# A change to a kernel

A Trainium2 kernel in raw Bass. Each change is traced through the code before it is run; then its result is given, and at the end why.

## The inputs

From the reference program:

~~~python
D_MODEL = 1024
BATCH = 1
SEQ = 256
DEPTH = 2
HEAD_DIM = 64
ATT_WIDTH = D_MODEL // 2
ATT_HEADS = ATT_WIDTH // HEAD_DIM
SG_WIDTH = D_MODEL // 4
SG_GROUPS = 4
SG_GROUP_DIM = SG_WIDTH // SG_GROUPS
CONV_WIDTH = D_MODEL // 4
MIX_WIDTH = ATT_WIDTH + SG_WIDTH + CONV_WIDTH
Q_OFF = 0
K_OFF = Q_OFF + ATT_WIDTH
V_OFF = K_OFF + ATT_WIDTH
SGU_OFF = V_OFF + ATT_WIDTH
SGV_OFF = SGU_OFF + SG_WIDTH
CA_OFF = SGV_OFF + SG_WIDTH
CG_OFF = CA_OFF + CONV_WIDTH
IN_COLS = CG_OFF + CONV_WIDTH
MOBA_BLOCK = 256
MOBA_TOPK = 3
Q_CHUNK = 128
SG_CHUNK = 128
CONV_TAPS = 31
ROPE_THETA = 10000.0
N_EXPERTS = 16
N_EXPERT_GROUPS = 4
EXPERTS_PER_GROUP = N_EXPERTS // N_EXPERT_GROUPS
TOP_K = 2
D_EXPERT = D_MODEL // 2
LN_EPS = 1e-5
NEG = -1e30
DEEPNORM_ALPHA = (2.0 * DEPTH) ** 0.25
DEEPNORM_BETA = (8.0 * DEPTH) ** -0.25
kernel_name = "hymba_moba_gmlp_conformer_grouped_moe"
_drawn_inputs = setup_inputs
def setup_inputs(seed: int = 0) -> dict:
    key = jax.random.key(seed)
    ks = jax.random.split(key, 24)
    f32 = jnp.float32
    nrm = lambda k, shape, sc: jax.random.normal(k, shape, f32) * sc
    gain = lambda k, shape: 1.0 + 0.02 * jax.random.normal(k, shape, f32)
    return {
        "x": jax.random.normal(ks[0], (BATCH, SEQ, D_MODEL), f32),
        "ln_in_g": gain(ks[1], (D_MODEL,)),
        "ln_in_b": nrm(ks[2], (D_MODEL,), 0.02),
        "w_in": nrm(ks[3], (DEPTH, D_MODEL, IN_COLS), D_MODEL ** -0.5),
        "w_out": nrm(ks[4], (DEPTH, MIX_WIDTH, D_MODEL), MIX_WIDTH ** -0.5 * DEEPNORM_BETA),
        "sg_ln_g": gain(ks[5], (DEPTH, SG_WIDTH)),
        "sg_ln_b": nrm(ks[6], (DEPTH, SG_WIDTH), 0.02),
        "sg_w": nrm(ks[7], (DEPTH, SG_GROUPS, SG_CHUNK, SG_CHUNK), SG_CHUNK ** -0.5),
        "sg_b": gain(ks[8], (DEPTH, SG_GROUPS, SG_CHUNK)),
        "conv_w": nrm(ks[9], (DEPTH, CONV_TAPS, CONV_WIDTH), CONV_TAPS ** -0.5),
        "conv_b": nrm(ks[10], (DEPTH, CONV_WIDTH), 0.02),
        "conv_ln_g": gain(ks[11], (DEPTH, CONV_WIDTH)),
        "conv_ln_b": nrm(ks[12], (DEPTH, CONV_WIDTH), 0.02),
        "ln_mix_g": gain(ks[13], (DEPTH, D_MODEL)),
        "ln_mix_b": nrm(ks[14], (DEPTH, D_MODEL), 0.02),
        "w_router": nrm(ks[15], (D_MODEL, N_EXPERTS), D_MODEL ** -0.5),
        "router_bias": nrm(ks[16], (N_EXPERTS,), 0.01),
        "w_gate": nrm(ks[17], (DEPTH, N_EXPERTS, D_MODEL, D_EXPERT), D_MODEL ** -0.5),
        "w_up": nrm(ks[18], (DEPTH, N_EXPERTS, D_MODEL, D_EXPERT), D_MODEL ** -0.5),
        "w_down": nrm(ks[19], (DEPTH, N_EXPERTS, D_EXPERT, D_MODEL), D_EXPERT ** -0.5 * DEEPNORM_BETA),
        "ln_ffn_g": gain(ks[20], (DEPTH, D_MODEL)),
        "ln_ffn_b": nrm(ks[21], (DEPTH, D_MODEL), 0.02),
    }
def setup_inputs(seed=0):
    import zlib
    import numpy as np
    out = dict(_drawn_inputs(seed))
    spreads = {}
    factors = {'sg_ln_g': 14.596,
     'sg_ln_b': 17.202,
     'sg_b': 4.627,
     'conv_b': 3.012,
     'conv_ln_g': 4.413,
     'conv_ln_b': 8.0}
    for name, (base, spread) in spreads.items():
        noise = np.random.default_rng([zlib.crc32(name.encode()), seed]).standard_normal(out[name].shape)
        drawn = base * np.exp(spread * noise) if base else spread * noise
        out[name] = __import__('jax').numpy.asarray(drawn.astype(out[name].dtype))
    for name, factor in factors.items():
        out[name] = (out[name] * factor).astype(out[name].dtype)
    return out
~~~

## The kernel

This version passes the check below. Parts that the changes do not touch are left out, as marked.

~~~python
import math
from contextlib import ExitStack
import numpy as np
import concourse.bass as bass
from concourse import mybir
ALU = mybir.AluOpType
ACT = mybir.ActivationFunctionType
AX_X = mybir.AxisListType.X
AX_XY = mybir.AxisListType.XY
F32 = mybir.dt.float32
BF16 = mybir.dt.bfloat16
I32 = mybir.dt.int32
F32R = mybir.dt.float32r
P = 128
SEQ = 256
TB = SEQ // P
D = 1024
KC = D // P
DEPTH = 2
HD = 64
HEADS = 8
ATT = HEADS * HD
SG = 256
GROUPS = 4
CV = 256
CB = CV // P
TAPS = 31
PAD = TAPS - 1
EXPERTS = 16
EGROUPS = 4
PER_GROUP = EXPERTS // EGROUPS
DE = 512
FC = DE // P
PAIRS = EXPERTS // 2
SLOTS = 64
ROUNDS = SEQ // SLOTS
EPS = 1e-5
NEG = -1e30
ALPHA = (2.0 * DEPTH) ** 0.25
SCALE = HD ** -0.5
BANK = 512
STRIP = 32
UNIT = 4096
RING = 9
MORE_RING = 3
SLABS = 5 + 2
PAIR_UNITS = 6
LAYER_UNITS = SLABS + PAIR_UNITS * PAIRS
EXTRAS = (RING, RING + 1)
EARLY = 3072
RING_UNITS = LAYER_UNITS - len(EXTRAS)
LOAD_ORDER = (0, 3, 4, 5, 1, 2) + tuple(range(6, PAIR_UNITS * PAIRS))
SLAB_COLS = [2048, 0, 512, 1536, 1024]
GROUP = 2
TURNS = GROUP * PAIR_UNITS // MORE_RING
ITERS = PAIRS // GROUP
assert GROUP * PAIR_UNITS % MORE_RING == 0
# ... lines 58 to 64 stand in the diff
ACT_COLUMNS = ((0, 0), (0, 1), (1, 0), (1, 1), (0, 2), (1, 2), (0, 3), (1, 3))
DVE_COLUMNS = ((0, 4), (0, 5), (0, 6), (1, 4), (1, 5), (0, 7), (1, 6), (1, 7))
SLAB_CHUNKS = (0, 1, 4, 5, 2, 6, 3, 7)
COMB_BANKS, LAST_COMB_BANKS = ((7, 4, 3, 0), (7, 4, 3, 1)), (7, 4, 2, 3)
TURNED = 4 * TB
TR_ACT, TR_DVE = TURNED + 4, TURNED + 1
LAST_TURN_BANK = 7
SCORE_BANKS = (5, 0)
TIE = -2e-38
T_WRT = 0
T_COS = T_WRT + KC * STRIP
T_SIN, T_IOTA, T_TIE, T_ID, T_FOLD = T_COS + 64, T_COS + 128, T_COS + 192, T_COS + 208, T_COS + 336
COL_NORMS = 2 * DEPTH
T_COL = T_FOLD + EXPERTS
T_TAPS = T_COL + COL_NORMS * 2 * KC
T_SGB = T_TAPS + CB * (DEPTH * TAPS + DEPTH)
T_BIAS = T_SGB + DEPTH * GROUPS
T_ROWS = T_BIAS + EXPERTS
T_COLS = T_ROWS + TB
ROUTER_COLS = DEPTH * KC * STRIP
OUT_CHUNKS = [4, 5, 6, 7, 0, 1, 2, 3]
SPLITS = 6
SPLITS_AHEAD = 3
IN_AHEAD = (9, 15)
IN_CHUNKS = 4 * KC
LATE = 3 * KC + KC // 2
LN_TILES = 4 * TB
SLAB_PIECES = 4
W_PIECES = SLAB_PIECES + 2 * KC
def small_table(ln_in_g, ln_in_b, conv_w, conv_b, sg_b, ln_mix_g, ln_mix_b, w_router, router_bias, ln_ffn_g, ln_ffn_b):
    t = np.zeros((P, T_COLS), np.float32)
    half = HD // 2
    inv = (10000.0 ** (-np.arange(half, dtype=np.float64) / half)).astype(np.float32)
    ang = np.arange(SEQ, dtype=np.float32)[:, None] * inv[None, :]
    for b in range(TB):
        t[:, T_COS + b * half:T_COS + (b + 1) * half] = np.cos(ang[b * P:(b + 1) * P].astype(np.float64))
        t[:, T_SIN + b * half:T_SIN + (b + 1) * half] = np.sin(ang[b * P:(b + 1) * P].astype(np.float64))
    place = np.arange(SLOTS)
    t[:, T_IOTA + 8 * (place % 8) + (place // 8 + 2 * (place % 8 // 2)) % 8] = 1 + place
    t[:, T_TIE:T_TIE + 16] = np.where(np.arange(4)[None, :] < np.arange(4)[:, None], TIE, 0.0).reshape(-1)
    r = np.arange(P)
    t[:, T_ID:T_ID + P] = r[:, None] == r[None, :]
    t[:, T_FOLD:T_FOLD + EXPERTS] = r[:, None] % STRIP == np.arange(EXPERTS)[None, :]
    t[:, T_WRT:T_COS].reshape(P, KC, STRIP)[:, :, 0:EXPERTS] = w_router.reshape(KC, P, EXPERTS).transpose(1, 0, 2)
    cols = t[:, T_COL:T_TAPS].reshape(P, COL_NORMS, 2, KC)
    norms = [(ln_in_g, ln_in_b)]
    for l in range(DEPTH):
        norms += [(ln_mix_g[l], ln_mix_b[l]), (ln_ffn_g[l], ln_ffn_b[l])]
    for n in range(COL_NORMS):
        for i in range(2):
            cols[:, n, i, :] = norms[n][i].reshape(KC, P).T
    taps = t[:, T_TAPS:T_SGB].reshape(P, CB, DEPTH * TAPS + DEPTH)
    taps[:, :, 0:DEPTH * TAPS] = conv_w.reshape(DEPTH * TAPS, CB, P).transpose(2, 1, 0)
    taps[:, :, DEPTH * TAPS:] = conv_b.reshape(DEPTH, CB, P).transpose(2, 1, 0)
    t[:, T_SGB:T_BIAS] = sg_b.reshape(DEPTH * GROUPS, P).T
    t[:, T_BIAS:T_ROWS] = router_bias[None, :]
    t[:, T_ROWS:T_COLS] = r[:, None] + P * np.arange(TB)[None, :] - SEQ
    return t
def order_table():
    r = np.arange(P)
    t = np.zeros((P, 3 * P), np.float32)
    t[:, 0:P] = r[:, None] < r[None, :]
    t[:, 2 * P:3 * P] = np.where(r[None, :] > r[:, None], np.float32(NEG), np.float32(0))
    return t
def weight_units(w_in, w_out, w_gate, w_up, w_down):
    units = np.empty((DEPTH, LAYER_UNITS, P, UNIT), np.float32)
    for l in range(DEPTH):
# ... lines 132 to 138 left out
        pairs = units[l, SLABS:].reshape(PAIRS, PAIR_UNITS, P, UNIT)
        gate_up = np.stack((w_gate[l], w_up[l])).reshape(2, PAIRS, 2, 4, 2, P, DE)
        pairs[:, 0:4] = gate_up.transpose(1, 3, 5, 4, 0, 2, 6).reshape(PAIRS, 4, P, UNIT)
        down = w_down[l].reshape(PAIRS, 2, FC, P, 2, BANK)
        pairs[:, 4:6] = down.transpose(0, 4, 3, 2, 1, 5).reshape(PAIRS, 2, P, UNIT)
    return units
def trunk(nc, x, units, small_cols, order_cols, ln_rows, branch_rows, sgw_cols, out):
    with ExitStack() as ctx:
# ... lines 147 to 150 left out
        bank = [ctx.enter_context(nc.psum_tensor(f"bank{i}", [P, BANK], F32)) for i in range(8)]
# ... lines 152 to 257 left out
        xe_pair = [nc.alloc_sbuf_tensor_at(f"xe_pair{i}", [P, KC, P], F32, offset=xT_at + 4 * KC * P * i) for i in range(2)]
# ... lines 259 to 285 left out
        rows_landed = sem("rows_landed")
# ... lines 287 to 371 left out
        main_sems = moe_sems("moe")
        for name in ("mark", "row_of", "rows_turned"):
            main_sems[name] = sem(f"moe_{name}")
        passes = []
        for l in range(DEPTH):
            m = Pass("main", used, landed, l * RING_UNITS + SLABS, l * LAYER_UNITS + SLABS, l * PAIRS, 1)
            m.s = main_sems
# ... lines 379 to 405 left out
        def _(sp):
# ... lines 407 to 444 left out
            for l in range(DEPTH):
# ... lines 446 to 456 left out
                with sp.If(n > SLOTS):
                    sp.wait_ge(used, (l + 1) * LAYER_UNITS)
                    sp.wait_ge(main.s["comb"], 4 * PAIRS * (l + 1))
# ... lines 460 to 465 left out
                    sp.wait_ge(more.used, MORE_RING + (ROUNDS - 1) * PAIRS * PAIR_UNITS)
# ... lines 467 to 474 left out
        def _(pe):
# ... lines 476 to 542 left out
                    w_hi = in_high(l, i)[:, :]
                    w_lo = in_low(l, i)
                    for k, (x, w) in enumerate(((xi_hi[l], w_hi), (xi_lo[l], w_hi), (xi_hi[l], w_lo))):
                        mm = pe.matmul(dst[:, :], x[:, c, b * P:(b + 1) * P], w,
                                       start=c == 0 and k == 0, stop=c == KC - 1 and k == 2)
                        if b == TB - 1 and k == 1:
                            mm.then_inc(in_chunk_used, 1)
                if last:
                    mm.then_inc(used, 1)
                return mm
            def experts(l, ps, pairs, rnd, it):
                s = ps.s
                pairs_before = rnd * PAIRS + it * GROUP
                groups_before = rnd * ITERS + it
                def nth(name, j, k=1, per=1):
                    pe.wait_ge(s[name], pairs_before * per + ((ps.pair0 + j) * per + k))
                def wait_pick(b):
                    pe.wait_ge(s["pick"], (l if ps.main else groups_before) * TB + (b + 1))
                def wait_xe(j, k):
                    if ps.main:
                        pe.wait_ge(s["xe"], (l * PAIRS + j) * KC + k)
                    else:
                        pe.wait_ge(s["xe"], groups_before * KC + k)
                def landed_unit(k):
                    if ps.main and k in EXTRAS:
                        i = EXTRAS.index(k)
                        pe.wait_ge(extra_landed[i], 16 * (2 - i) * (l + 1))
                        return extra[i][:, :]
                    n = ring_unit(l, k) if ps.main else k
                    at = n % ps.ring
                    turns = rnd * (ITERS * TURNS * 16) + it * (TURNS * 16)
                    pe.wait_ge(ps.landed[at], turns + 16 * (n // ps.ring + 1))
                    return ring[:, at, :]
                def first_pair():
                    for b in range(TB):
                        wait_pick(b)
                    for c in range(KC):
                        for b in range(TB):
                            mm = pe.matmul(bank[FIRST_BANKS[c // 2]][:, c % 2 * P:(c % 2 + 1) * P],
                                           normal[:, b, c * P:(c + 1) * P], first_pick[:, b, :],
                                           start=b == 0, stop=b == TB - 1)
                        if c % 2 == 1:
                            mm.then_inc(s["gathered"], 1)
                def gather(p):
                    dst = bank[MORE_BANKS[p]]
                    for c in (2 * p, 2 * p + 1):
                        half = slice(c % 2 * GROUP * P, (c % 2 + 1) * GROUP * P)
                        for b in range(TB):
                            wait_pick(b)
                            for part in (n_hi, n_lo):
                                mm = pe.matmul(dst[:, half], part[:, b, c * P:(c + 1) * P], pick[:, b, :],
                                               start=c % 2 == 0 and b == 0 and part is n_hi, stop=b == TB - 1 and part is n_lo,
                                               skip_group_check=True)
                    mm.then_inc(s["gathered"], 1)
                def number(j, dst):
                    pe.wait_ge(casts, 4)
                    pe.wait_ge(s["mark"], l * (PAIRS - 1) + j)
                    for b in range(TB):
                        mm = pe.matmul(dst, mark_bf[j % 2][:, b, :], rows_bf[:, b:b + 1], start=b == 0, stop=b == TB - 1)
                    return mm
                def turn_rows(j):
                    pe.wait_ge(rows_landed, 16 * (l * (PAIRS - 1) + j))
# ... lines 605 to 611 stand in the diff
                def turn_pick(j):
                    nth("pick_w", j)
                    if j >= 2:
                        added(j - 2, 4)
                    if ps.main and j + 2 < pairs:
                        number(j + 2, bank[j % 2][:, SEQ:SEQ + 1])
                    for b in range(TB):
                        mm = pe.transpose(bank[j % 2][:, b * P:(b + 1) * P], pick_w[:, b, :], ident)
                    mm.then_inc(s["pick_t"], 1)
                def gate_up(j):
                    x, at = (xe_pair[j % 2], 0) if ps.main else (xe, (j % GROUP) * P)
                    for u in range(4):
# ... lines 624 to 631 stand in the diff
                                added(j - 2, 3)
                            for e in range(2):
                                mm = pe.matmul(bank[2 + m][e * SLOTS:(e + 1) * SLOTS, :],
                                               x[:, k, at + e * SLOTS:at + (e + 1) * SLOTS], w[:, c, m, e, :],
                                               start=k == 0, stop=k == KC - 1)
                            if k == KC - 1 and m == 0:
                                mm.then_inc(s["gate_done"], 1)
                        mm.then_inc(ps.used, 1)
                def turn_hid(j):
                    nth("hid", j)
                    for c in range(FC):
                        mm = pe.transpose(bank[2][:, c * P:(c + 1) * P], hid[:, c * P:(c + 1) * P], ident)
                    mm.then_inc(s["hid_t"], 1)
                def down(j):
# ... lines 646 to 653 stand in the diff
                            for e in range(2):
                                mm = pe.matmul(bank[5 + n][e * SLOTS:(e + 1) * SLOTS, :], hidT[:, k, e * SLOTS:(e + 1) * SLOTS],
                                               w[:, k, e, :], start=k == 0, stop=k == FC - 1)
                        mm.then_inc(ps.used, 1)
                def added(j, k):
                    nth("added", j, k - (2 * l if ps.main else 0), 4)
                def add_rows(j):
                    added(j - 1, 4)
                    for b in range(TB):
                        pe.matmul(bank[LAST_COMB_BANKS[2 + b]][:, :], ident, acc[:, b, BANK:D], start=True, stop=False)
                def combine(j, parts):
                    for k in parts:
                        n, b = k // 2, k % 2
                        if k == 0:
                            nth("back", j)
                        if b == 0:
                            nth("y_lo", j, n + 1, 2)
                        banks = LAST_COMB_BANKS if ps.main and j == pairs - 1 else COMB_BANKS[j % 2]
                        if k < 2 and j:
                            added(j - 1, k + 1)
                        rows_in_bank = ps.main and j == pairs - 1 and n == 1
                        for part in (y_hi, y_lo):
                            mm = pe.matmul(bank[banks[k]][:, :], back[:, b, :], part[:, n * BANK:(n + 1) * BANK],
                                           start=part is y_hi and not rows_in_bank, stop=part is y_lo)
                        mm.then_inc(s["comb"], 1)
                fullest_here = None
                if ps.main:
                    first_pair()
                    number(1, bank[7][:, 0:1]).then_inc(first_numbered, 1)
                else:
                    for p in range(CHUNK_PAIRS):
                        gather(p)
                for j in range(pairs):
                    if ps.main and j == pairs - 1:
                        pe.wait_ge(routed, l + 1)
                        fullest_here = pe.value_load(fullest[0:1, l:l + 1], min_val=0, max_val=SEQ)
# ... lines 690 to 696 stand in the diff
                    if j:
                        combine(j - 1, (2, 3))
                    down(j)
                if ps.main:
                    add_rows(pairs - 1)
                    combine(pairs - 1, (2, 3))
                else:
                    combine(pairs - 1, range(4))
                return fullest_here
            def more_rounds(l):
                pe.wait_ge(normal_again[l], LOW_AGAIN)
                with pe.Fori(0, ROUNDS - 1) as rnd:
                    with pe.Fori(0, ITERS) as it:
                        experts(l, passes[l][1], GROUP, rnd, it)
            def layer(l):
                u0 = l * RING_UNITS
                for b in range(TB):
                    turn(normal, b, 2 * TB * l + 2 * b)
                w = unit_at(u0).rearrange("p (h c n) -> p h c n", h=2, c=KC)
                for k in (2, 3):
                    if l == 0 and k == 2:
                        pe.wait_ge(first_half_in, 16)
                    elif k == 2:
                        wait_unit(pe, u0)
                    for n, c in enumerate(SLAB_CHUNKS):
                        if k == 2 and c < 4:
                            pe.wait_ge(tr_act, TR_ACT * l + columns_made(ACT_COLUMNS, TB - 1, c))
                        elif k == 2:
                            pe.wait_ge(tr_dve, TR_DVE * l + columns_made(DVE_COLUMNS, TB - 1, c))
                        mm = pe.matmul(bank[4 + k // 2][:, (k % 2) * SEQ:(k % 2 + 1) * SEQ],
                                       w[:, 1 - k // 2, c, (k % 2) * P:(k % 2 + 1) * P], xT[:, c, :], start=n == 0, stop=n == KC - 1)
                    if l == 0 and k == 2:
                        sum_rows()
                for b in range(TB):
                    pe.wait_ge(xi_hi_ready, TB * l + b + 1)
                    pe.wait_ge(xi_lo_ready, TB * l + b + 1)
                for c in range(KC):
                    if c % 2 == 0:
                        pe.wait_ge(w_lo_ready, W_PIECES * l + c // 2 + 1)
                    for k in range(2):
                        for n, (wp, xp) in enumerate(((slab_hi, xi_hi[l]), (slab_hi, xi_lo[l]), (slab_lo[l], xi_hi[l]))):
                            mm = pe.matmul(bank[4][:, k * SEQ:(k + 1) * SEQ], wp[:, c, k * P:(k + 1) * P], xp[:, c, :],
                                           start=c == 0 and k == 0 and n == 0, stop=c == KC - 1 and n == 2,
                                           skip_group_check=True)
                mm.then_inc(used, 1)
                for i in range(3 * KC):
                    for b in range(TB):
                        in_product(l, i, b)
                pe.wait_ge(conv_step, CB * TAPS * (l + 1))
                for b in range(TB):
                    for cb in range(CB):
                        mm = pe.transpose(bank[4][:, b * CV + cb * P:b * CV + (cb + 1) * P],
                                          conv[:, cb, b * P:(b + 1) * P], ident)
                mm.then_inc(convT_pe, 1)
                pe.wait_ge(sig_ready, l + 1)
                for c in range(KC):
                    mm = in_product(l, 3 * KC + c, 0)
                mm.then_inc(v0_pe, 1)
                pe.wait_ge(rot_done, 2 * TB * (l + 1))
                for b in range(TB):
                    for i in range(2):
                        for hp in range(HEADS // 2):
# ... lines 759 to 867 left out
                return experts(l, main, PAIRS, 0, 0)
# ... lines 869 to 887 left out
        def _(act):
# ... lines 889 to 903 left out
                n = l * RING_UNITS + 1 + i // KC
                if i % KC == 0:
                    act.wait_ge(landed[n % RING], 16 * (n // RING + 1))
                if in_after[i] and i < LATE:
                    act.wait_ge(in_chunk_used, IN_CHUNKS * l + in_after[i])
                if i == 3 * KC:
                    act.wait_ge(used, l * LAYER_UNITS + 1)
                    act.wait_ge(xi_lo_ready, TB * (l + 1))
                act.activation(in_high(l, i)[:, :], unit_at(n)[:, i % KC * BANK:(i % KC + 1) * BANK], ACT.Copy)\
                   .then_inc(in_hi_ready, 1)
            def slab_high(l):
                n = l * RING_UNITS
                act.wait_ge(landed[n % RING], 16 * (n // RING + 1))
                raw = unit_at(n)[:, UNIT // 2:].rearrange("p (c n) -> p c n", c=KC)
                for i in range(SLAB_PIECES):
                    at = slice(2 * i, 2 * i + 2)
                    act.activation(slab_hi[:, at, :], raw[:, at, :], ACT.Copy).then_inc(w_hi_ready, 1)
            def w_high(l, i):
                n = l * RING_UNITS + 5 + i // KC
                if i % KC == 0:
                    act.wait_ge(landed[n % RING], 16 * (n // RING + 1))
                if i >= SPLITS:
                    act.wait_ge(chunk_used, 2 * KC * l + i - SPLITS + 1)
                c = OUT_CHUNKS[i % KC]
                act.activation(w_split[i % SPLITS][:, 0, :], unit_at(n)[:, c * BANK:(c + 1) * BANK], ACT.Copy)\
                   .then_inc(w_hi_ready, 1)
            def half_turned(l, b, half):
                act.wait_ge(tr_pe, 4 * (3 * l + 2) + 2 * b + half + 1)
                n = 2 if b == 1 and half == 1 else 4
                act.activation(xT[:, 4 * half:4 * half + n, b * P:(b + 1) * P],
                               bank[2 * b + half][:, 0:n * P].rearrange("p (c t) -> p c t", c=n), ACT.Copy).then_inc(tr_act, 1)
            def strips_out(l, b):
                act.wait_ge(strips_pe, TB * l + b + 1)
                act.activation(part_logits[:, b, :], bank[4 + 2 * b][:, 0:P], ACT.Copy).then_inc(strips_copied, 1)
            def x_high(l):
                for half in range(2):
                    for b in range(TB):
                        act.wait_ge(tr_pe, 4 * (3 * l + 1) + TB * half + b + 1)
                        act.activation(x_hi[:, 4 * half:4 * half + 4, b * P:(b + 1) * P],
                                       bank[(5 + 2 * b, b)[half]][:, :].rearrange("p (c t) -> p c t", c=4), ACT.Copy)\
                           .then_inc(x_hi_ready, 1)
            def save_normal(l, b):
                act.wait_ge(norm_ready, TB * l + b + 1)
                act.dma_start(normal_rows[l][b * P:(b + 1) * P, :], normal[:, b, :]).then_inc(normal_saved, 16)
            def experts(l, ps, pairs, rnd, it):
                s = ps.s
                pairs_before = rnd * PAIRS + it * GROUP
                groups_before = rnd * ITERS + it
                units_before = pairs_before * PAIR_UNITS
                def nth(name, j, k=1, per=1):
                    act.wait_ge(s[name], pairs_before * per + ((ps.pair0 + j) * per + k))
                def scaled_tokens(dst, src, c):
                    act.activation(dst, src, ACT.Identity, scale=col_par[:, 2 * l + 1, 0, c:c + 1],
                                   bias=col_par[:, 2 * l + 1, 1, c:c + 1]).then_inc(s["xe"], 1)
                def gathered_tokens():
                    width = P if ps.main else GROUP * P
                    for p in range(CHUNK_PAIRS):
                        act.wait_ge(s["gathered"], (l if ps.main else groups_before) * CHUNK_PAIRS + (p + 1))
                        src = bank[(FIRST_BANKS if ps.main else MORE_BANKS)[p]]
                        for c in (2 * p, 2 * p + 1):
                            scaled_tokens((xe_pair[0] if ps.main else xe)[:, c, :], src[:, c % 2 * width:(c % 2 + 1) * width], c)
                def turned_tokens(j):
# ... lines 966 to 977 stand in the diff
                       .then_inc(s["slot_gate"], 1)
                    nth("slot_gate", j)
                    if ps.main and j == 0:
                        act.wait_ge(h_ready, 2 * TB * (l + 1))
                        act.wait_ge(normal_saved, 16 * TB * (l + 1))
                    for n in range(2):
# ... lines 984 to 989 stand in the diff
            act.activation(strip_sums[:, :, :], bank[5][:, 0:2 * DEPTH].rearrange("p (l i) -> p l i", l=DEPTH),
                           ACT.Copy).then_inc(shift_copied, 1)
            for l in range(DEPTH):
                scaled_columns(l)
                in_x_high(l)
                slab_high(l)
                if l == 0:
                    act.wait_ge(shift_pe, 2)
                    act.activation(router_rows[:, :, :, :],
                                   bank[7][:, 0:2 * DEPTH * EXPERTS].rearrange("p (l i e) -> p l i e", l=DEPTH, i=2),
                                   ACT.Copy, scale=2.0).then_inc(shift_copied, 1)
                for i in range(IN_AHEAD[l]):
                    in_w_high(l, i)
                act.wait_ge(used, l * LAYER_UNITS + 1)
                act.activation(conv_sig, bank[5][:, :].rearrange("p (c t) -> p c t", c=CB), ACT.Sigmoid)\
                   .then_inc(sig_ready, 1)
                for i in range(IN_AHEAD[l], IN_CHUNKS):
                    in_w_high(l, i)
                act.wait_ge(in_chunk_used, IN_CHUNKS * l + 12)
                act.dma_start(branch_par.rearrange("p i n -> p (i n)"), bcast_row(branch_rows[l], 4 * SG)).then_inc(rows_in, 16)
                act.dma_start(sgwT.rearrange("p g t -> p (g t)"), sgw_cols[l]).then_inc(sgw_in, 16)
                act.wait_ge(in_chunk_used, IN_CHUNKS * l + 3 * KC)
                load_ln_rows(2 * l)
                act.wait_ge(used, l * LAYER_UNITS + 4)
                for b in range(TB):
                    act.activation(uv[:, b, :], bank[6 + b][:, :], ACT.Gelu_apprx_tanh).then_inc(gelu_ready, 1)
                act.wait_ge(v0_pe, l + 1)
                act.activation(v_rows[:, 0, :], bank[5][:, :], ACT.Copy).then_inc(v_ready, 1)
                for b in range(TB):
                    for i in range(2):
                        act.wait_ge(qkT_pe, 4 * l + 2 * b + i + 1)
                        act.activation(qkT[:, i, :, b * P:(b + 1) * P],
                                       bank[2 * i + b][:, :].rearrange("p (c t) -> p c t", c=4), ACT.Copy)\
                           .then_inc(qkT_act, 1)
                act.wait_ge(conv_ln_done, TB * (l + 1))
                act.activation(mix[:, :, ATT + SG:D], mix[:, :, ATT + SG:D], ACT.Silu).then_inc(conv_out, 1)
                for qb in range(TB):
                    act.wait_ge(max_ready, TB * l + qb + 1)
                    for hd in range(HEADS):
                        if qb == 0:
                            src, dst = bank[6 + hd % 2][:, (hd // 2) * P:(hd // 2 + 1) * P], prob0[:, hd, :]
                        else:
                            src = bank[2 * (hd // 4) + hd % 2][:, (hd // 2 % 2) * SEQ:(hd // 2 % 2 + 1) * SEQ]
                            dst = prob1[:, hd, :]
                        act.activation(dst, src, ACT.Exp, bias=neg_max[:, qb, hd:hd + 1], scale=SCALE,
                                       accum_out=row_sum[:, qb, hd:hd + 1]).then_inc(exp_done, 1)
                act.wait_ge(used, l * LAYER_UNITS + 5)
                act.activation(v_rows[:, 1, :], bank[5][:, :], ACT.Copy).then_inc(v_ready, 1)
                for g in (1, 3, 5):
                    act.wait_ge(probT_pe, 6 * l + g + 1)
                    act.activation(probT[:, g, :], bank[(g + 6) % 8][:, :], ACT.Copy).then_inc(probT_act, 1)
                act.wait_ge(probT_pe, 6 * (l + 1))
                for i in range(SPLITS_AHEAD):
                    w_high(l, i)
                x_high(l)
                act.wait_ge(tr_pe, 4 * (3 * l + 2))
                for i in range(SPLITS_AHEAD, 2 * KC):
                    w_high(l, i)
                act.wait_ge(h_ready, 2 * TB * l + TB)
                load_ln_rows(1 + 2 * l)
                act.preload_act_table(ACT.Sigmoid)
# ... lines 1051 to 1064 left out
                experts(l, main, PAIRS, 0, 0)
# ... lines 1066 to 1078 left out
        def _(pool):
# ... lines 1080 to 1096 left out
            def gain_and_shift(l, b):
                pool.wait_ge(norm_ready, TB * l + b + 1)
                pool.wait_ge(par_in, 16 * (2 * l + 2))
                pool.tensor_tensor(h[:, b, :], normal[:, b, :], ln_par[:, 0, :], ALU.mult).then_inc(gain_step, 1)
                products[0] += 1
                pool.wait_ge(gain_step, products[0])
                pool.tensor_tensor(h[:, b, :], h[:, b, :], ln_par[:, 1, :], ALU.add).then_inc(h_ready, 1)
            def router_weights(n):
                pool.tensor_tensor(w_rt_gain[:, n, :, :], w_rt,
                                   col_par[:, 2 * n + 1, 0, :].unsqueeze(2).to_broadcast([P, KC, STRIP]),
                                   ALU.mult).then_inc(w_rt_scaled, 1)
            def in_w_low(l, i):
                pool.wait_ge(in_hi_ready, IN_CHUNKS * l + i + 1)
                at, cols = (l * RING_UNITS + 1 + i // KC) % RING, slice(i % KC * BANK, (i % KC + 1) * BANK)
                pool.tensor_tensor(in_low(l, i), ring[:, at, cols], in_high(l, i)[:, :].bitcast(F32),
                                  ALU.subtract).then_inc(in_lo_ready, 1)
            def rotate(l, i):
                for b in range(TB):
                    pool.wait_ge(rot_products, 2 * TB * l + 2 * i + b + 1)
                    a = by_cos[b].rearrange("p (h x d) -> p h x d", h=HEADS, x=2)
                    s = by_sin[b].rearrange("p (h x d) -> p h x d", h=HEADS, x=2)
                    o = qk_rows[:, b, i * ATT:(i + 1) * ATT].rearrange("p (h x d) -> p h x d", h=HEADS, x=2)
                    pool.tensor_tensor(o[:, :, 0, :], a[:, :, 0, :], s[:, :, 1, :], ALU.subtract)
                    pool.tensor_tensor(o[:, :, 1, :], a[:, :, 1, :], s[:, :, 0, :], ALU.add).then_inc(rot_done, 1)
            def rows_of_pair(l, j):
                pool.wait_ge(main_sems["row_of"], l * (PAIRS - 1) + j)
                pool.indirect_dma_start(rows[j % 2][:, :], None, normal_rows[l],
                                        bass.IndirectOffsetOnAxis(ap=row_of[:, j % 2:j % 2 + 1], axis=0),
                                        bounds_check=SEQ - 1, oob_is_err=False).then_inc(rows_landed, 16)
            for l in range(DEPTH):
                pool.wait_ge(tr_pe, 4 * (3 * l) + 4)
                pool.memset(glu[:, :, 0:PAD], 0.0).then_inc(pads_ready, 1)
                if l == 0:
                    pool.wait_ge(table_in, 16)
                    router_weights(0)
                for i in range(min(LATE, 4 * KC - 2)):
                    in_w_low(l, i)
                rotate(l, 0)
                for i in range(4 * KC - 2, LATE):
                    in_w_low(l, i)
                rotate(l, 1)
                inverse_deviations(TB)
                pool.wait_ge(sgw_in, 16 * (l + 1))
                pool.affine_select(out=sgwT, in_=sgwT, compare_op=ALU.is_ge, fill=0.0, base=0,
                                   pattern=[[0, GROUPS], [1, P]], channel_multiplier=-1).then_inc(sgw_masked, 1)
                inverse_deviations(TB)
                for i in range(LATE, IN_CHUNKS):
                    in_w_low(l, i)
                pool.wait_ge(prob_ready, 3 * l + 1)
                pool.tensor_tensor(prob0, prob0, row_inv[:, 0, :].unsqueeze(2).to_broadcast([P, HEADS, P]), ALU.mult)\
                    .then_inc(prob0_ready, 1)
                inverse_deviations(TB)
                pool.wait_ge(main_sems["gathered"], CHUNK_PAIRS * (l + 1))
                pool.wait_ge(normal_saved, 16 * TB * (l + 1))
                rows_of_pair(l, 1)
                for b in range(TB):
                    gain_and_shift(l, b)
                for b in range(TB):
                    pool.wait_ge(h_ready, 2 * TB * l + TB + b + 1)
                    pool.tensor_scalar(acc[:, b, :], h[:, b, :], ALPHA, 1.0, ALU.mult, ALU.mult).then_inc(acc_init, 1)
                if l < DEPTH - 1:
                    pool.wait_ge(shift_pe, 1)
# ... lines 1159 to 1164 stand in the diff
        def _(dve):
            steps = [0]
            def mark(ins):
                steps[0] += 1
                ins.then_inc(dve_step, 1)
                return steps[0]
            def step(ins):
                dve.wait_ge(dve_step, mark(ins))
            norms = [0]
            def norm_stats(src, b, width):
                parts = max(1, width // BANK)
                w = width // parts
                for k in range(parts):
                    ins = dve.bn_stats(stats[:, b, k, :], src[:, k * w:(k + 1) * w])
                step(ins)
                return norm_variance(b, parts)
            def norm_variance(b, parts):
                i = norms[0]
                norms[0] += 1
                step(dve.bn_aggr(mv[:, b, :], stats[:, b, 0:parts, :]))
                dve.tensor_scalar(var_eps[:, i:i + 1], mv[:, b, 1:2], EPS, None, ALU.add).then_inc(ln_var, 1)
                return i
            def norm_apply(i, src, dst, b, gain, shift, signal):
                step(dve.scalar_tensor_tensor(out=dst, in0=src, scalar=mv[:, b, 0:1], in1=gain,
                                              op0=ALU.subtract, op1=ALU.mult))
                dve.wait_ge(ln_rstd, i + 1)
                dve.scalar_tensor_tensor(out=dst, in0=dst, scalar=rstd[:, i:i + 1], in1=shift,
                                         op0=ALU.mult, op1=ALU.add).then_inc(signal, 1)
            def norm_center(i, src, b):
                dve.wait_ge(ln_rstd, i + 1)
                dve.tensor_scalar(normal[:, b, :], src, mv[:, b, 0:1], rstd[:, i:i + 1], ALU.subtract, ALU.mult)\
                   .then_inc(norm_ready, 1)
            def input_center(i, src, b):
                dve.wait_ge(ln_rstd, i + 1)
                for half in range(2):
                    at = slice(half * BANK, (half + 1) * BANK)
                    dve.tensor_scalar(normal[:, b, at], src[:, at], mv[:, b, 0:1], rstd[:, i:i + 1], ALU.subtract, ALU.mult)\
                       .then_inc(input_ready, 1)
            def layer_norms(src, dst, gain, shift, width, signal):
                i = [norm_stats(src(b), b, width) for b in range(TB)]
                for b in range(TB):
                    norm_apply(i[b], src(b), dst(b), b, gain, shift, signal)
            def half_turned(l, b):
                dve.wait_ge(last_turned, l + 1)
                dve.tensor_copy(xT[:, 6:8, b * P:(b + 1) * P],
                                bank[LAST_TURN_BANK][:, 2 * P:4 * P].rearrange("p (c t) -> p c t", c=2)).then_inc(tr_dve, 1)
            def scaled_columns(l):
                for b, c in DVE_COLUMNS:
                    dve.wait_ge(tr_pe, 12 * l + 2 * b + 2)
                    dve.tensor_scalar(xT[:, c, b * P:(b + 1) * P], bank[2 * b + 1][:, (c - 4) * P:(c - 3) * P],
                                      col_par[:, 2 * l, 0, c:c + 1], col_par[:, 2 * l, 1, c:c + 1],
                                      ALU.mult, ALU.add).then_inc(tr_dve, 1)
            def in_x_low(l):
                for b in range(TB):
                    dve.wait_ge(xi_hi_ready, TB * l + b + 1)
                    for half in range(2):
                        x = slice(4 * half, 4 * half + 4), slice(b * P, (b + 1) * P)
                        ins = dve.tensor_tensor(xi_lo[l][:, x[0], x[1]], xT[:, x[0], x[1]],
                                                xi_hi[l][:, x[0], x[1]].bitcast(F32), ALU.subtract)
                    ins.then_inc(xi_lo_ready, 1)
            def slab_low(l):
                raw = unit_at(l * RING_UNITS)[:, UNIT // 2:].rearrange("p (c n) -> p c n", c=KC)
# ... lines 1227 to 1338 left out
            def experts(l, ps, pairs, rnd, it):
                s = ps.s
                pairs_before = rnd * PAIRS + it * GROUP
# ... lines 1342 to 1364 left out
                def row_numbers(j, src):
                    if j >= 3 or l:
                        dve.wait_ge(rows_landed, 16 * (l * (PAIRS - 1) + max(j - 2, 0)))
                    dve.tensor_scalar(row_of[:, j % 2:j % 2 + 1], src, float(SEQ), None, ALU.add).then_inc(s["row_of"], 1)
                def weighted_picks(j):
# ... lines 1370 to 1376 left out
                    else:
                        dve.wait_ge(s["mark"], l * (PAIRS - 1) + j)
# ... lines 1379 to 1406 left out
                for j in range(pairs):
# ... lines 1408 to 1419 left out
                    if ps.main and j + 2 < pairs:
                        row_numbers(j + 2, bank[j % 2][:, SEQ:SEQ + 1])
                    if j + 1 < pairs:
                        weighted_picks(j + 1)
                        if ps.main and j + 3 < pairs:
                            nth("pick_w", j + 1)
                            marks(j + 3)
                    for n in range(2):
# ... lines 1428 to 1432 left out
                        if ps.main and j == pairs - 1 and n == 0:
                            add_back(j, (0, 1))
                            sum_stats(j, (0, 1))
                if not ps.main:
                    for parts in ((0, 1), (2, 3)):
                        add_back(pairs - 1, parts)
                        sum_stats(pairs - 1, parts)
                    dve.wait_ge(s["stats"], 4 * (rnd * ITERS + it + 1))
                return fullest_here
            def last_stats(l, b):
                main = passes[l][0]
                dve.wait_ge(main.s["comb"], 4 * PAIRS * (l + 1) - 1 + b)
# ... lines 1445 to 1453 left out
            for l in range(DEPTH):
# ... lines 1455 to 1546 left out
                n = experts(l, main, PAIRS, 0, 0)
# ... lines 1548 to 1613 left out
~~~

## The check

Each version is built for the chip and then run in the instruction-level simulator with its race detector on. The run must end, and the outputs must be finite and agree with the reference within bounds. A version can fail by a data race, a semaphore race, a deadlock, NaN or inf, wrong values, a read of memory that it has not written, or a refusal by the build. The simulator fills memory that was never written with NaN and refuses most reads of bytes that still belong to an earlier tile.

## Change 1, to the kernel above

~~~diff
--- before.py
+++ after.py
@@ -58,7 +58,7 @@
 KEEP_START, KEEP_ROUTER, KEEP_SLOTS, KEEP_TURN = 14, 12, 4, 10
 KEEP_FIRST = 3
 FIRST_BANKS = (0, 1, 4, 6)
-TURN_BANKS, MORE_BANKS = (5, 6), (0, 1, 7, 4)
+TURN_BANKS, MORE_BANKS = ((7, 4),) + ((5, 6),) * (PAIRS - 2), (0, 1, 7, 4)
 CHUNK_PAIRS = KC // 2
 ROWS_AGAIN = 16 * TB
 HIGH_AGAIN, LOW_AGAIN = ROWS_AGAIN + TB, ROWS_AGAIN + 2 * TB
@@ -605,7 +605,7 @@
                     for c in range(KC):
                         if c % 4 == 0 and j >= 2:
                             nth("y_lo", j - 2, c // 4 + 1, 2)
-                        mm = pe.transpose(bank[TURN_BANKS[c // 4]][:, c % 4 * P:(c % 4 + 1) * P],
+                        mm = pe.transpose(bank[TURN_BANKS[j - 1][c // 4]][:, c % 4 * P:(c % 4 + 1) * P],
                                           rows[j % 2][:, c * P:(c + 1) * P], ident)
                         if c % 4 == 3:
                             mm.then_inc(s["rows_turned"], 1)
@@ -624,8 +624,8 @@
                         w = landed_unit(PAIR_UNITS * j + u).rearrange("p (c m e n) -> p c m e n", c=2, m=2, e=2)
                         for c, m in (((0, 0), (0, 1), (1, 0), (1, 1)) if u < 3 else ((0, 0), (1, 0), (0, 1), (1, 1))):
                             k = 2 * u + c
-                            if j == 0 and m == 0:
-                                wait_xe(0, k + 1)
+                            if (j == 0 or ps.main and j == 1) and m == 0:
+                                wait_xe(j, k + 1)
                             elif ps.main and k == 0 and m == 0:
                                 wait_xe(j, KC)
                             if j >= 2 and k == 0 and m == 1:
@@ -646,8 +646,10 @@
                     nth("hidT", j)
                     for n in range(2):
                         w = landed_unit(PAIR_UNITS * j + 4 + n).rearrange("p (k e n) -> p k e n", k=FC, e=2)
-                        if ps.main and j + 1 < pairs:
+                        if ps.main and 0 < j < pairs - 1:
                             wait_xe(j + 1, 4 * (n + 1))
+                        if ps.main and j == 0 and n == 1:
+                            turn_rows(1)
                         for k in range(FC):
                             if ps.main and j == pairs - 1 and n == 1 and k == 2:
                                 combine(j, (0, 1))
@@ -690,7 +692,7 @@
                     gate_up(j)
                     if j:
                         combine(j - 1, (0, 1))
-                    if ps.main and j + 1 < pairs:
+                    if ps.main and 0 < j < pairs - 1:
                         turn_rows(j + 1)
                     turn_pick(j)
                     turn_hid(j)
@@ -966,12 +968,12 @@
                     for half in range(2):
                         act.wait_ge(s["rows_turned"], 2 * (l * (PAIRS - 1) + j - 1) + half + 1)
                         for c in range(4 * half, 4 * half + 4):
-                            scaled_tokens(xe_pair[j % 2][:, c, :], bank[TURN_BANKS[half]][:, c % 4 * P:(c % 4 + 1) * P], c)
+                            scaled_tokens(xe_pair[j % 2][:, c, :], bank[TURN_BANKS[j - 1][half]][:, c % 4 * P:(c % 4 + 1) * P], c)
                 gathered_tokens()
                 for j in range(pairs):
                     nth("gate_done", j)
                     act.activation(silu, bank[2][:, :], ACT.Silu).then_inc(s["silu"], 1)
-                    if ps.main and j + 1 < pairs:
+                    if ps.main and 0 < j < pairs - 1:
                         turned_tokens(j + 1)
                     nth("pick_t", j)
                     act.activation(unread, bank[j % 2][:, 0:SEQ], ACT.Copy, accum_out=slot_gate[:, j % 2:j % 2 + 1])\
@@ -984,6 +986,8 @@
                         act.wait_ge(ps.used, units_before + (ps.used0 + PAIR_UNITS * j + 5 + n))
                         act.activation(y_hi[:, n * BANK:(n + 1) * BANK], bank[5 + n][:, :], ACT.Copy,
                                        scale=slot_gate[:, j % 2:j % 2 + 1]).then_inc(s["y_hi"], 1)
+                        if ps.main and j == 0 and n == 0:
+                            turned_tokens(1)
             act.preload_act_table(ACT.Identity)
             act.wait_ge(table_in, 16)
             act.wait_ge(shift_pe, 1)
@@ -1159,6 +1163,7 @@
                     router_weights(l + 1)
                 for j in range(2, PAIRS):
                     pool.wait_ge(used, l * LAYER_UNITS + SLABS + PAIR_UNITS * (j - 2) + 4)
+                    pool.wait_ge(main_sems["rows_turned"], 2 * (l * (PAIRS - 1) + j - 1))
                     rows_of_pair(l, j)
                 inverse_deviations(TB)
         @block.vector
~~~

### Trace

1. The hunks, in order.
 - `TURN_BANKS` becomes a tuple of seven pairs: (7, 4) first, then six times (5, 6). `MORE_BANKS` is unchanged.
 - `turn_rows` indexes `TURN_BANKS[j - 1]`.
 - `gate_up`: in main, pair 1 waits on `xe` chunk by chunk instead of for all KC.
 - `down`: for j=0 the `xe` waits go, and `turn_rows(1)` is issued inside n=1.
 - PE pair loop: `turn_rows(j + 1)` runs only for j = 1 to 6.
 - ScalarE `turned_tokens`: new bank index. The call for pair 1 moves from after `silu` of j=0 to after the n=0 `y_hi`.
 - GpSimd: each j from 2 waits `rows_turned` before `rows_of_pair(j)`.

2. Shapes and indices. PAIRS is 8, so `TURN_BANKS` has 1 + 6 = 7 entries. j runs 1 to 7, so j - 1 is 0 to 6. Each pair holds two bank numbers and `c // 4` is 0 or 1. Each transpose writes a 128-column piece of a 512-column fp32 bank, as before. Operand types do not change.

3. Is every pair still turned once, in order? PE: `down(0)` gives pair 1, then j=1..6 gives pairs 2..7. ScalarE: pair 1 at j=0, then pairs 2..7. `rows_turned` in layer l stands at 14l + 2(j - 1) before pair j. ScalarE waits 2(7l + j - 1) + half + 1, so for l=0, j=1 it waits 1 and 2, and for l=1, j=7 it waits 27 and 28. The counts agree.

4. Bank 7, first hazard: `number(1, bank[7][:, 0:1])` leaves a row number there that VectorE must read before the transposes overwrite it. `turn_rows(1)` starts with `pe.wait_ge(rows_landed, 16 * (l * 7 + 1))`. That DMA is issued after GpSimd waits `row_of` at 7l + 1, which VectorE's `row_numbers` increments on the instruction reading the number. The call for pair 1 is left out, but `row_of` of that count can come only from it. The chain orders the read before the write.

5. Bank 4: `FIRST_BANKS[2]` held gathered chunks 4 and 5, read by ScalarE in `gathered_tokens`. `gate_up(0)` waits `wait_xe(0, k + 1)` for k up to 7, all eight reads, before `down(0)`. That closes the overwrite. Bank 4 is otherwise untouched by `gate_up` (banks 2, 3), `turn_pick` (0), `turn_hid` (2) and `down` (5, 6).

6. Next writer of banks 7 and 4: `COMB_BANKS[0]` = (7, 4, 3, 0), so `combine(0, (0, 1))` writes 7 and 4 after `gate_up(1)`. Can it overwrite turned rows that ScalarE still reads? `gate_up(1)` now waits `wait_xe(1, k + 1)` with m == 0 for k = 0..7, reaching (8l + 1)·8 + 8. `xe` is incremented by each `scaled_tokens` on completion, so all eight reads are over. For u=3 the m=0 entries are visited as c=0 then c=1, still covering k=6 and 7, and m=1 of a chunk always follows its m=0. Ordered.

7. Data into `gate_up(1)`: chunk k of `xe_pair[1]` is awaited by count 8 + k + 1 in layer 0. ScalarE increments in chunk order, and its queue is strict FIFO by the Trainium skill's PSUM page. The `elif` for k=0 still serves j of 2 and more. In the extra rounds `ps.main` is false, so only j=0 waits, as the old text had it.

8. Removed waits in `down(0)`: `wait_xe(1, 4)` and `wait_xe(1, 8)` guarded banks 5 and 6 while they held turned rows. Now pair 1 is not there. What else might be read in 5 and 6? Bank 6 held first-pair chunks, closed by the eight `xe` waits. Bank 5 is a score bank for the router; formerly `turn_rows(1)` wrote it behind a VectorE step reached through `rows_landed`. Now `down(0)` stands behind `pick_w`, and `hidT`, produced after the hid product, so routing on the in-order VectorE lies earlier. Holds on the printed lines.

9. `turn_rows(2)`, on banks 5 and 6, waits `y_lo` of pair 0, halves 1 and 2. VectorE forms `y_lo` after `y_hi`, so the readers of `down(0)`'s result have finished there. Unchanged.

10. Deadlock at j=0. ScalarE: silu, slot gate, `h_ready`, `normal_saved`, `y_hi` n=0, `turned_tokens(1)`, `y_hi` n=1. PE: `down` n=0 increments `used` after its matmuls, then n=1 waits its unit, then `rows_landed`, then turns. GpSimd issued `rows_of_pair(1)` before `gain_and_shift`, so `rows_landed` needs nothing that PE does in `down`. `h_ready` comes from GpSimd work after that issue and depends on nothing moved. ScalarE's wait on `rows_turned` needs only PE's transposes, and PE waits on ScalarE next in `gate_up(1)`. No cycle.

11. The semaphore `rows_landed`. `number(2)` is in `turn_pick(0)`, which now precedes `turn_rows(1)`. Could pair 2's DMA then run beside pair 1's and fill the count of 16 early? The DMA page of the Trainium skill describes exactly that hazard for two DMAs sharing a semaphore. The added GpSimd wait for j=2 is `rows_turned` ≥ 2(7l + 1), reached only after PE passed its wait on pair 1's full count. So pair 2 is issued later. For j=3 it is 2(7l + 2), after `turn_rows(2)`. For j=7 it is 2(7l + 6), from `turn_rows(6)` at j=5. Each is reachable: its DMA was issued earlier, for j=2 ahead of the loop and for the others one loop trip earlier.

12. Reuse of `rows[j % 2]`: pair 3 overwrites `rows[1]`, read by `turn_rows(1)`; GpSimd's wait on pair 2's turns implies it. Pair 1 of layer 1 overwrites `rows[1]` of pair 7, turned long before `gathered` of layer 1. `row_of[1]` for pair 3 is rewritten after `rows_landed` of pair 1. All hold.

13. `xe_pair[1]` lies over part of `xT`. Its first write now comes later than before, so earlier readers are no nearer. Pair 3 writes it after `gate_done(2)`, which PE issues after all of `gate_up(1)`.

14. Weighing. The riskiest new access is the transposes into banks 7 and 4 within `down(0)`; `rows_landed` behind `row_of`, and the `xe` waits of `gate_up(0)`, close it at entry, and `wait_xe(j, k + 1)` closes its exit. The left-out routing lines could use bank 7 later, but nothing printed points there. The forecast is a pass.

Verdict before the run: it passes the check (chance of passing: 88 in 100).

### Result

The version passed the check. It also gave the right result on a Trainium2 chip.

## Why change 1 passed

A near version failed with a semaphore race:

~~~text
SemaphoreRace: PE (I-1495) waits for semaphore $118 rows_landed >= 16, which can be met by Pool (I-6947) (incremented it to 16) and also by Pool (I-6968) (incremented it to 32): on hardware the wait may pass after either.
~~~

From that version to this one:

~~~diff
--- before.py
+++ after.py
@@ -1164,4 +1164,5 @@
                 for j in range(2, PAIRS):
                     pool.wait_ge(used, l * LAYER_UNITS + SLABS + PAIR_UNITS * (j - 2) + 4)
+                    pool.wait_ge(main_sems["rows_turned"], 2 * (l * (PAIRS - 1) + j - 1))
                     rows_of_pair(l, j)
                 inverse_deviations(TB)
~~~

The change moves `turn_rows(1)` from ahead of `turn_pick(0)` into `down(0)`, at `if ps.main and j == 0 and n == 1:`. `turn_pick(0)` issues `number(2, ...)`, so VectorE can raise `row_of` for pair 2 before PE reaches its wait `pe.wait_ge(rows_landed, 16 * (l * (PAIRS - 1) + j))` for pair 1. Before the change, PE passed that wait first.

GpSimd's `used` wait for j=2 asks only for the four gate and up units of pair 0. With that alone, the gather of pair 2 may be in flight beside that of pair 1, both on `rows_landed`. The near version's message says this: PE's wait for 16 can be met by the increment to 16 and also by the one to 32. The message names no pair, but the printed counts do: `rows_of_pair` adds 16 for each gather, so these are the gathers of pairs 1 and 2 in layer 0.

The added `pool.wait_ge(main_sems["rows_turned"], 2 * (l * (PAIRS - 1) + j - 1))` asks for 2 at l=0, j=2. Only the transposes behind PE's wait supply it, so pair 2's gather starts afterwards.

The rule comes from the message. The Trainium skill's DMA page gives the chip's reason: engines finish independently, so two transfers in flight on one semaphore can fill the count early.

The trace in hindsight. The forecast was right, and step 11 decided it: it saw that `number(2)` "now precedes `turn_rows(1)`" and closed the shared count with the added GpSimd wait. Its values 2(7l + 1), 2(7l + 2) and 2(7l + 6) recount correctly.



Step 14 named the bank 7 and 4 transposes as riskiest; the near version's run points to the semaphore of step 11. Step 4 leaned on the left-out call of `row_numbers` for pair 1, step 8 on left-out routing lines for bank 5, and step 9 on the left-out forming of `y_lo`. The pass settles those doubts, and the deadlock question of step 10, for the simulator; the chip run gave the right result.

To carry over. When a wait on a DMA semaphore moves later on its engine, check whether the instruction it used to precede leads to the next DMA on that semaphore. If it does, find a wait at the issuing engine that holds the next DMA until the first count has arrived in full or has been consumed.
